# A change to a kernel

A Trainium2 kernel in raw Bass for eight cores. Each change is traced through the code before it is run; then its result is given, and at the end why.

## The inputs

From the reference program:

~~~python
D_MODEL = 1024
BATCH = 8
SEQ = 4096
DEPTH = 1
CTX_LEN = 256
GRID_W = 64
D_RNN = 1024
N_LRU_BLOCKS = 16
LRU_BLOCK = D_RNN // N_LRU_BLOCKS
CONV_W = 4
LRU_C = 8.0
N_HEADS = 16
HEAD_DIM = 64
D_NA = N_HEADS * HEAD_DIM
WIN_R = 8
WIN_C = 16
QBLK_C = 16
KBLK_C = 32
ROPE_BASE = 10000.0
N_EXPERTS = 16
D_EXPERT = 2048
EC_CAPACITY = 2
IN_SIZES = (D_RNN, D_RNN, D_NA, D_NA, D_NA, D_MODEL, D_MODEL)
N_IN = sum(IN_SIZES)
EPS = 1e-6
NEG_INF = -1e30
def setup_inputs(seed: int = 0) -> dict:
    key = jax.random.key(seed)
    ks = jax.random.split(key, 24)
    f32 = jnp.float32
    def nrm(k, shape, fan_in):
        return jax.random.normal(k, shape, f32) * (fan_in ** -0.5)
    def small(k, shape):
        return 0.02 * jax.random.normal(k, shape, f32)
    u = jax.random.uniform(ks[14], (DEPTH, 2, D_RNN), f32, minval=0.9, maxval=0.999)
    p = u ** (1.0 / LRU_C)
    lam = jnp.log(p) - jnp.log1p(-p)
    return {
        'x': jax.random.normal(ks[0], (BATCH, SEQ, D_MODEL), f32),
        'c': jax.random.normal(ks[1], (BATCH, D_MODEL), f32),
        'ctx': jax.random.normal(ks[2], (BATCH, CTX_LEN, D_MODEL), f32),
        'c_ctx': jax.random.normal(ks[3], (D_MODEL,), f32),
        'w_mod': nrm(ks[4], (DEPTH, D_MODEL, 6 * D_MODEL), D_MODEL),
        'b_mod': small(ks[5], (DEPTH, 6 * D_MODEL)),
        'w_in': nrm(ks[6], (DEPTH, D_MODEL, N_IN), D_MODEL),
        'b_in': small(ks[7], (DEPTH, N_IN)),
        'conv_w': nrm(ks[8], (DEPTH, CONV_W, D_RNN), CONV_W),
        'conv_b': small(ks[9], (DEPTH, D_RNN)),
        'lru_wa': nrm(ks[10], (DEPTH, 2, N_LRU_BLOCKS, LRU_BLOCK, LRU_BLOCK), LRU_BLOCK),
        'lru_ba': small(ks[11], (DEPTH, 2, D_RNN)),
        'lru_wi': nrm(ks[12], (DEPTH, 2, N_LRU_BLOCKS, LRU_BLOCK, LRU_BLOCK), LRU_BLOCK),
        'lru_bi': small(ks[13], (DEPTH, 2, D_RNN)),
        'lru_lambda': lam,
        'na_rpb': 0.1 * jax.random.normal(ks[15], (DEPTH, N_HEADS, 2 * WIN_R - 1, 2 * WIN_C - 1), f32),
        'w_proj_rnn': nrm(ks[16], (DEPTH, D_RNN, D_MODEL), D_RNN),
        'w_proj_na': nrm(ks[17], (DEPTH, D_NA, D_MODEL), D_NA),
        'w_out': nrm(ks[18], (DEPTH, D_MODEL, D_MODEL), D_MODEL),
        'w_router': nrm(ks[19], (DEPTH, D_MODEL, N_EXPERTS), D_MODEL),
        'w_exp_gate': nrm(ks[20], (DEPTH, N_EXPERTS, D_MODEL, D_EXPERT), D_MODEL),
        'w_exp_up': nrm(ks[21], (DEPTH, N_EXPERTS, D_MODEL, D_EXPERT), D_MODEL),
        'w_exp_down': nrm(ks[22], (DEPTH, N_EXPERTS, D_EXPERT, D_MODEL), D_EXPERT),
        'final_norm': 1.0 + small(ks[23], (D_MODEL,)),
    }
~~~

## The kernel

This version passes the check below. Parts that the changes do not touch are left out, as marked.

~~~python
import numpy as np
from contextlib import ExitStack
import concourse.bass as bass
import concourse.mybir as mybir
from concourse.bass_utils import run_bass_kernel_spmd
import ml_dtypes
F32 = mybir.dt.float32
BF16 = mybir.dt.bfloat16
I32 = mybir.dt.int32
U16 = mybir.dt.uint16
AF = mybir.ActivationFunctionType
ALU = mybir.AluOpType
D = 1024
NLAT = 4096
NCTX = 256
TE = NLAT + NCTX
# ... lines 17 to 25 left out
        self.off = SB_LO
    def sb(self, name, n, dtype=F32):
        size = {F32: 4, I32: 4, BF16: 2, U16: 2}[dtype]
        self.off = (self.off + 31) // 32 * 32
        t = self.nc.alloc_sbuf_tensor_at(name, [128, n], dtype, offset=self.off)
        self.off += n * size
        assert self.off <= SB_HI, (name, self.off)
        return t[:, :]
# ... lines 34 to 37 left out
    def wait_ge(self, sem, value):
        if value > self.seen.get(id(sem), 0):
            self.e.wait_ge(sem, value)
            self.seen[id(sem)] = value
def spans(n0, n1, step=512):
    return [(t, min(t + step, n1)) for t in range(n0, n1, step)]
def build_nc():
# ... lines 45 to 63 left out
    binv_d = din("bin_v", [128, D])
# ... lines 65 to 84 left out
    yrT_d = dscratch("yrT_s", [8, 128, 8, 512], BF16)
    ynT_d = dscratch("ynT_s", [8, 128, 8, 512], BF16)
    vall_d = dscratch("vall_s", [TE, 8 * 129], BF16)
    xn2_d = dscratch("xn2_s", [NLAT, D], BF16)
    modb_d = dscratch("modb_s", [128, 4096], F32)
    sg_d = dscratch("sg_s", [2, 8, 128, 8, 512], BF16)
    win_v = win_d.rearrange("(k p) n -> p k n", p=128)
    wmod_v = wmod_d.rearrange("(k p) j -> p k j", p=128)
    es = ExitStack()
    with es:
# ... lines 95 to 99 left out
        banks = [psum[:, 512 * i:512 * (i + 1)] for i in range(8)]
# ... lines 101 to 106 left out
        mem = Map(nc)
# ... lines 108 to 113 left out
        xnTv = xnT.rearrange("p (k t) -> p k t", k=8)
# ... lines 115 to 134 left out
        s_xin = ring("xin_in", 4)
# ... lines 136 to 148 left out
        def sp_prep(e, w):
# ... lines 150 to 155 left out
            for ti in range(34):
                src = ctx_d[ti * 128:(ti + 1) * 128, :] if ti < 2 else x_d[(ti - 2) * 128:(ti - 1) * 128, :]
# ... lines 158 to 234 left out
        def dve_prep(e, w):
# ... lines 236 to 249 left out
            for s_ in range(2):
                e.tensor_tensor(out=mpv[:, s_, :], in0=b6v[:, :, s_], in1=bmpp[:, 0:16], op=ALU.add).then_inc(d_rc, 1)
                w.wait_ge(d_rc, 3 + s_)
                e.tensor_scalar(out=mpv[:, s_, 8:16], in0=mpv[:, s_, 8:16], scalar1=1.0, scalar2=None, op0=ALU.add).then_inc(d_mp, 1)
            w.wait_ge(d_mp, 2)
            for ti in range(34):
# ... lines 256 to 264 left out
                for k in (4, 5, 6, 7):
                    hb = 1
                    w.wait_ge(p_tr, 2 * ti + hb + 1)
                    e.tensor_scalar(out=xnTv[:, k, ti * 128:(ti + 1) * 128], in0=banks[2 * (ti % 3) + hb][:, (k % 4) * 128:(k % 4 + 1) * 128],
                                    scalar1=mpv[:, s_, 8 + k:9 + k], scalar2=mpv[:, s_, k:k + 1],
                                    op0=ALU.mult, op1=ALU.add).then_inc(d_ev, 1)
                if ti in MOD_AT:
# ... lines 272 to 274 left out
                    e.tensor_tensor(out=modrow[0:2, o:o + 512], in0=banks[7][0:2, :], in1=bmrow[0:2, o:o + 512], op=ALU.add).then_inc(d_mod, 1)
            for n in (4, 5):
                w.wait_ge(p_bc, n + 1)
                e.tensor_scalar(out=modb[:, n * 512:(n + 1) * 512], in0=banks[6 + n % 2][:, :], scalar1=1.0, scalar2=None,
                                op0=ALU.add).then_inc(d_bc, 1)
# ... lines 280 to 290 stand in the diff
        cb = mem.sb("cb", 8)
        lb = mem.sb("lb", 32)
        lam = mem.sb("lam", 16)
# ... lines 294 to 299 stand in the diff
        NSG = 4
        SGT = [mem.sb("SGT%d" % i, 1024, BF16) for i in range(NSG)]
# ... lines 302 to 306 left out
        LTILES = spans(NCTX, TE)
# ... lines 308 to 310 left out
        p_lt, a_lt = sem("p_lru_tile"), sem("a_lru_tile")
        a_ex = sem("a_lru_exp")
        a_xcb = sem("a_xcb")
        d_cv, d_conv = sem("d_conv_step"), sem("d_conv")
        d_ix, d_ir, d_sc = sem("d_ixc"), sem("d_iroot"), sem("d_scan")
# ... lines 316 to 319 left out
        LT = {}
# ... lines 321 to 342 left out
        NB = 8
        def sum_chunk(t1):
            return max(t1 - NCTX - 1, 0) // 1024
        def sp_lru_consts(e, w):
            for (dst, src) in ((cw, convw_d), (cb, convb_d), (lb, lrub_d), (lam, lam_d), (binl, binpp_d)):
                e.dma_start(out=dst, in_=src).then_inc(s_lc, 16)
        def sp_lru(e, w):
            for i in range(64):
                u, t = divmod(2 * i, 8)
# ... lines 352 to 357 stand in the diff
            wlv = wl.rearrange("p (k n) -> p k n", k=8)
            if j:
                w.wait_ge(p_lt, LT["g", j - 1, 7] + 1)
            e.dma_start(out=wlv[:, :, 0:128], in_=win_v[:, :, j * 128:(j + 1) * 128]).then_inc(s_wl[j % 2], 16)
            e.dma_start(out=wlv[:, :, 128:256], in_=win_v[:, :, D + j * 128:D + (j + 1) * 128]).then_inc(s_wl[j % 2], 16)
        def load_wg4(e, w, j):
            w4v = wg4[j % 2].rearrange("p (g m) -> p g m", g=4)
            if j >= 2:
                w.wait_ge(p_lt, LT["z", j - 2, 1, 0, 8] + 1)
# ... lines 367 to 369 left out
        def load_wgc(e, w, u):
            if u >= 2:
                w.wait_ge(p_lt, LT["m", 8 * u - 9] + 1)
            e.dma_start(out=wgc[u % 2].rearrange("p (k n) -> p k n", k=8),
                        in_=win_v[:, :, 5 * D + u * 128:5 * D + (u + 1) * 128]).then_inc(s_wgc[u % 2], 16)
# ... lines 375 to 379 left out
        def pool_lru(e, w):
            load_wl(e, w, 1)
            for j in range(8):
                if j < 7:
                    load_wg4(e, w, j + 1)
                    load_wgc(e, w, 2 * j + 2)
# ... lines 386 to 391 stand in the diff
                    e.tensor_tensor(out=IB[1][:, c0:c1], in0=IB[0][:, c0:c1], in1=IB[1][:, c0:c1], op=ALU.add).then_inc(q_h, 1)
                w.wait_ge(d_yb, 4 * (j + 1))
                e.dma_start(out=yrT_d[:, :, j, :].rearrange("t p c -> p t c"),
                            in_=GY[j % 2].rearrange("p (t c) -> p t c", t=8)).then_inc(s_yr, 16)
            w.wait_ge(s_yr, 128)
        def pe_lru(e, w):
            def in_proj(j):
                wlv = wl.rearrange("p (k n) -> p k n", k=8)
                w.wait_ge(s_wl[j % 2], 32 * (j // 2 + 1))
                for kind, c0, tiles in (("x", 128, ETILES), ("g", 0, LTILES)):
                    for t, (t0, t1) in enumerate(tiles):
                        g = LT[kind, j, t]
                        w.wait_ge(a_lt, g - NB + 1)
# ... lines 405 to 407 left out
                        ins.then_inc(p_lt, 1)
            def merge_gate(n):
# ... lines 410 to 414 left out
                w.wait_ge(a_lt, g - NB + 1)
                for k in range(8):
                    ins = e.matmul(banks[g % NB][:, :], lhsT=wv[:, k, :], rhs=xnTv[:, k, t0:t1], start=(k == 0), stop=(k == 7))
                ins.then_inc(p_lt, 1)
            def gates(j, d_, a_):
                w4v = wg4[j % 2].rearrange("p (g m) -> p g m", g=4)
                w.wait_ge(s_wg4[j % 2], 64 * (j // 2 + 1))
                w.wait_ge(a_xcb, j + 1)
                for t, (t0, t1) in enumerate(ETILES):
                    g = LT["z", j, d_, a_, t]
                    w.wait_ge(a_lt, g - NB + 1)
                    e.matmul(banks[g % NB][:, 0:t1 - t0], lhsT=w4v[:, d_ * 2 + a_, :], rhs=XCB[:, t0:t1],
                             start=True, stop=True).then_inc(p_lt, 1)
# ... lines 428 to 436 left out
            for j in range(8):
                if j < 7:
                    in_proj(j + 1)
# ... lines 440 to 445 stand in the diff
            w.wait_ge(a_lc, 1)
            e.activation(out=cneg, in_=cneg, func=AF.Ln, bias=epsc[:, 1:2], scale=1.0).then_inc(a_lc, 1)
            def in_proj(j):
                w.wait_ge(d_conv, j)
                for t, (t0, t1) in enumerate(ETILES):
                    g = LT["x", j, t]
                    w.wait_ge(p_lt, g + 1)
                    e.activation(out=XIN[:, t0:t1], in_=banks[g % NB][:, 0:t1 - t0], func=AF.Identity,
                                 bias=binl[:, 8 + j:9 + j], scale=1.0).then_inc(a_lt, 1)
                w.wait_ge(s_yr, 16 * (j - 1))
                for t, (t0, t1) in enumerate(LTILES):
                    g = LT["g", j, t]
                    w.wait_ge(p_lt, g + 1)
                    e.activation(out=GY[j % 2][:, t0 - NCTX:t1 - NCTX], in_=banks[g % NB][:, 0:t1 - t0],
                                 func=AF.Gelu_apprx_tanh, bias=binl[:, j:j + 1], scale=1.0).then_inc(a_lt, 1)
            def merge_gate(n):
                g = LT["m", n]
                w.wait_ge(p_lt, g + 1)
                i, h = divmod(n, 2)
                w.wait_ge(s_sg[i % NSG], 16 * (i // NSG))
                e.activation(out=SGT[i % NSG][:, 512 * h:512 * h + 512], in_=banks[g % NB][:, :], func=AF.Sigmoid,
                             bias=binl[:, 40 + n // 8:41 + n // 8], scale=1.0).then_inc(a_lt, 1)
            def gates(j, d_, a_):
# ... lines 469 to 471 left out
                for t, (t0, t1) in enumerate(ETILES):
                    g = LT["z", j, d_, a_, t]
                    w.wait_ge(p_lt, g + 1)
                    if a_ and j:
                        w.wait_ge(q_h if d_ == 0 else d_yb, 4 * (j - 1) + sum_chunk(t1) + 1)
                    e.activation(out=dst[:, t0:t1], in_=banks[g % NB][:, 0:t1 - t0], func=AF.Sigmoid,
                                 bias=lbv[:, d_, a_, j:j + 1], scale=1.0).then_inc(a_lt, 1)
# ... lines 479 to 485 left out
            def exps(j, d_):
                w.wait_ge(d_lc, 2)
                w.wait_ge(a_lt, LT["z", j, d_, 0, 8] + 1)
# ... lines 489 to 512 left out
        def dve_lru(e, w):
# ... lines 514 to 518 left out
            def conv(j):
                w.wait_ge(a_lt, LT["x", j, 8] + 1)
                if j:
                    w.wait_ge(a_xcb, j)
                e.tensor_scalar(out=XC, in0=XIN, scalar1=cwv[:, j, 2:3], scalar2=cb[:, j:j + 1],
                                op0=ALU.mult, op1=ALU.add).then_inc(d_cv, 1)
                steps[0] += 1
                for kk in (0, 1, 3):
                    o = kk - 2
                    w.wait_ge(d_cv, steps[0])
                    for (s0, s1) in ((0, NCTX), (NCTX, TE)):
# ... lines 530 to 535 left out
                        elif kk == 3:
                            ins.then_inc(d_conv, 1)
# ... lines 538 to 540 left out
            def ixc(j):
                for d_ in range(2):
                    w.wait_ge(a_lt, LT["z", j, d_, 1, 8] + 1)
                    w.wait_ge(d_conv, j + 1)
                    e.tensor_tensor(out=IB[d_], in0=IB[d_], in1=XC, op=ALU.mult).then_inc(d_ix, 1)
            def scan(j, d_):
# ... lines 547 to 549 left out
                w.wait_ge(d_ix, 2 * (j + 1))
                e.tensor_tensor(out=Ib, in0=Ib, in1=XR, op=ALU.mult).then_inc(d_ir, 1)
                w.wait_ge(d_ir, n + 1)
                if d_ == 0:
                    e.tensor_tensor_scan(out=Ib, data0=AA, data1=Ib, initial=0.0, op0=ALU.mult, op1=ALU.add).then_inc(d_sc, 1)
                else:
                    e.tensor_tensor_scan(out=Ib[:, 0:NCTX][:, ::-1], data0=AA[:, 0:NCTX][:, ::-1], data1=Ib[:, 0:NCTX][:, ::-1],
                                         initial=0.0, op0=ALU.mult, op1=ALU.add).then_inc(d_cv, 1)
                    steps[0] += 1
                    w.wait_ge(d_cv, steps[0])
                    e.tensor_tensor_scan(out=Ib[:, NCTX:TE][:, ::-1], data0=AA[:, NCTX:TE][:, ::-1],
                                         data1=Ib[:, NCTX:TE][:, ::-1], initial=Ib[:, 0:1],
                                         op0=ALU.mult, op1=ALU.add).then_inc(d_sc, 1)
            conv(0)
            for j in range(8):
                ixc(j)
# ... lines 566 to 611 stand in the diff
        Wr = mem.sb("Wr", 8 * D, BF16)
        Wn = mem.sb("Wn", 8 * D, BF16)
        Wo = mem.sb("Wo", 8 * D, BF16)
        modb3 = mem.sb("modb3", 4096)
        wrt = mem.sb("wrt", 128)
        assert mem.off <= m_xnT
# ... lines 618 to 624 left out
        s_wq = ring("wq_in", 2)
        s_wv, s_bv, s_rpf = sem("wv_in"), sem("bv_in"), sem("rpf_in")
        s_cs = ring("cs_in", 2)
        q_one = sem("q_vones")
        q_z = sem("q_ebzero")
        p_qk, a_qk, p_rp = sem("p_qk"), sem("a_qk"), sem("p_rot")
        q_t1, d_t2, q_rope = sem("q_cos"), sem("d_sin"), sem("q_rope")
        a_rp = sem("a_bias")
        p_vp, d_vp = sem("p_v"), sem("d_v")
        s_vst = ring("v_out", 4)
        s_v = ring("v_in", 4)
        s_vc = ring("vc_in", 2)
# ... lines 637 to 682 left out
        for G in range(NU + 4):
# ... lines 684 to 690 left out
        for G in range(NU + 12):
            if rot_at(G) is not None:
                MISC.append(("r", rot_at(G)))
            if ytr_at(G) is not None:
                MISC.append(("y", ytr_at(G)))
        MISC_N = {job: i for i, job in enumerate(MISC)}
        def misc_free(w, job):
            i = MISC_N[job]
            if i:
                kind, n = MISC[i - 1]
                if kind == "r":
# ... lines 702 to 707 stand in the diff
            return (0, 1, 1, 2)[cb]
        def qk_tile(X):
            hp, i = divmod(X, 17)
            if i == 0:
                return hp, 1, 0, NCTX
            c, which = divmod(i - 1, 2)
            return hp, which, NCTX + 512 * c, NCTX + 512 * (c + 1)
        def sp_na(e, w):
            e.dma_start(out=binn, in_=binpp_d).then_inc(s_nc, 16)
            e.dma_start(out=rperm, in_=rperm_d).then_inc(s_nc, 16)
            def load_cs(k):
                c = k % 8
                w.wait_ge(d_t2, 2 * (k - 1))
                w.wait_ge(q_t1, 2 * (k - 1))
                e.dma_start(out=CS[k % 2][:, 0:512], in_=cos_d[:, c * 512:(c + 1) * 512]).then_inc(s_cs[k % 2], 16)
                e.dma_start(out=CS[k % 2][:, 512:1024], in_=sin_d[:, c * 512:(c + 1) * 512]).then_inc(s_cs[k % 2], 16)
            def load_rpf(i):
                w.wait_ge(a_rp, i)
                e.dma_start(out=rpf, in_=rpbg_d[i // 3, :, i % 3 * 576:(i % 3 + 1) * 576]).then_inc(s_rpf, 16)
            def load_vc(hp):
                w.wait_ge(p_pv, 32 * (hp - 1))
                e.dma_start(out=VC[hp % 2].rearrange("p (t c) -> p t c", t=2),
                            in_=vall_d[0:NCTX, hp * 129:(hp + 1) * 129].rearrange("(t p) c -> p t c", p=128)).then_inc(s_vc[hp % 2], 16)
            def load_v(q):
                hp, cb = divmod(q, 4)
                w.wait_ge(p_pv, 8 * (q - NVQ + 1))
                w.wait_ge(s_v[q % 4], 64 * (q // 4))
                src = vall_d[NCTX:TE, hp * 129:(hp + 1) * 129].rearrange("(g b k) c -> b k g c", b=4, k=64)
                for b in range(4):
                    e.dma_start(out=VT[q % NVQ][b * 32:(b + 1) * 32, :].rearrange("p (g c) -> p g c", g=16),
                                in_=src[b, kcol0(cb):kcol0(cb) + 32, :, :]).then_inc(s_v[q % 4], 16)
# ... lines 739 to 764 stand in the diff
                load_cs(k)
            load_rpf(6)
            for hp in range(8):
                for u in range(48):
                    G = 48 * hp + u
                    if u == 5 and hp:
                        w.wait_ge(d_yn, 8 * hp)
                        e.dma_start(out=ynT_d[:, :, hp - 1, :].rearrange("t p c -> p t c"),
                                    in_=YN.rearrange("p (t c) -> p t c", t=8)).then_inc(s_yn, 16)
# ... lines 774 to 779 left out
                    if u % 8 == 2 and 6 * hp + u // 8 + 7 < 48:
                        load_rpf(6 * hp + u // 8 + 7)
                    if G == 48 * 7 + 8:
                        w.wait_ge(p_qk, 136)
                        e.dma_start(out=modb3, in_=modb_d).then_inc(s_mb3, 16)
                        e.dma_start(out=wrt, in_=wrt_d).then_inc(s_wrt, 16)
            w.wait_ge(d_yn, 64)
            e.dma_start(out=ynT_d[:, :, 7, :].rearrange("t p c -> p t c"),
# ... lines 788 to 803 stand in the diff
                w.wait_ge(s_cs[k % 2], 32 * (k // 2 + 1))
                w.wait_ge(q_rope, n - 1)
                e.tensor_tensor(out=T1[n % 2], in0=QF[n % 2], in1=CS[k % 2][:, 0:512], op=ALU.mult).then_inc(q_t1, 1)
            def add(n):
                hp, i = divmod(n, 16)
                c, which = divmod(i, 2)
# ... lines 810 to 812 left out
                if which == 0:
                    e.tensor_tensor(out=QR[hp % 2][:, 512 * c:512 * (c + 1)], in0=T1[n % 2], in1=T2[n % 2], op=ALU.add).then_inc(q_rope, 1)
                else:
                    kv = KB[hp % 2].rearrange("p (b r c) -> p b r c", b=4, c=32)[:, :, 8 * c:8 * c + 8, :]
                    t1 = T1[n % 2].rearrange("p (r c) -> p r c", c=64)
                    t2 = T2[n % 2].rearrange("p (r c) -> p r c", c=64)
                    for cb in range(4):
                        k0 = kcol0(cb)
                        ins = e.tensor_tensor(out=kv[:, cb, :, :], in0=t1[:, :, k0:k0 + 32], in1=t2[:, :, k0:k0 + 32], op=ALU.add)
                    ins.then_inc(q_rope, 1)
            for n in range(16):
                cos(n)
# ... lines 825 to 837 stand in the diff
                    add(rot_done_at(G))
            w.wait_ge(p_qk, 136)
            for i, (dstv, src) in enumerate(((Wrv, wpr_d), (Wnv, wpn_d), (Wov, wout_d))):
                e.dma_start(out=dstv, in_=src.rearrange("(k p) n -> p k n", p=128)).then_inc(s_w3[i], 16)
        def pe_na(e, w):
            def qk_half(X, half):
                hp, which, t0, t1 = qk_tile(X)
                wv_ = wq[hp % 2].rearrange("p (k n) -> p k n", k=8)
                w.wait_ge(s_wq[hp % 2], 32 * (hp // 2 + 1))
                w.wait_ge(a_qk, X - 1)
                for k in range(4 * half, 4 * half + 4):
                    ins = e.matmul(banks[5 + X % 2][:, 0:t1 - t0], lhsT=wv_[:, k, which * 128:(which + 1) * 128],
                                   rhs=xnTv[:, k, t0:t1], start=(k == 0), stop=(k == 7))
                if half:
                    ins.then_inc(p_qk, 1)
            def rot(n):
                w.wait_ge(s_nc, 32)
# ... lines 855 to 868 stand in the diff
                b0 = 2 * (G % 2)
                Kv = KC[hp % 2]
                Kl = KB[hp % 2][:, 2048 * cb:2048 * (cb + 1)]
                Qv = QR[hp % 2].rearrange("p (r c) -> p r c", c=64)
# ... lines 873 to 892 left out
            def pv(q, T):
# ... lines 894 to 897 left out
                w.wait_ge(s_vc[hp % 2], 16 * (hp // 2 + 1))
# ... lines 899 to 920 left out
            def y_tr(F):
# ... lines 922 to 924 left out
                for t in range(4):
                    ins = e.transpose(bkv[:, t * 128:(t + 1) * 128], YB4[F % 2][:, t * 128:(t + 1) * 128], identb)
                ins.then_inc(p_yt, 1)
            for X in range(17):
                qk_half(X, 0)
# ... lines 930 to 938 stand in the diff
                if G + 1 < NU:
                    scores(G + 1)
                if G < NU and half_at(G) is not None:
                    qk_half(*half_at(G))
                if rot_at(G) is not None:
# ... lines 944 to 948 left out
        def act_na(e, w):
            w.wait_ge(s_nc, 32)
            def evac(X):
                hp, which, t0, t1 = qk_tile(X)
                bcol = (2 + which) * 8 + hp
                w.wait_ge(p_qk, X + 1)
# ... lines 955 to 964 left out
            def bias(i):
# ... lines 966 to 968 left out
                e.activation(out=expb[hp % 2][:, m * 576:(m + 1) * 576], in_=rpf, func=AF.Exp).then_inc(a_rp, 1)
            def es(G):
# ... lines 971 to 973 left out
                if kind == "c":
                    C = 4 * q + i
                    w.wait_ge(p_pv, 2 * C - 4)
                    e.activation(out=EC[C % 3].rearrange("p (h c) -> p h c", h=2), in_=sv, func=AF.Exp, scale=0.125).then_inc(a_es, 1)
# ... lines 978 to 989 left out
            for G in range(NU):
# ... lines 991 to 993 left out
                hp, u = divmod(G, 48)
                if u % 8 == 1 and hp < 7:
                    bias(6 * hp + 6 + u // 8)
        def dve_na(e, w):
            def sin(n):
                k = n // 2
                w.wait_ge(p_rp, n + 1)
# ... lines 1001 to 1017 stand in the diff
                ebv = EB[L % 5].rearrange("p (h c) -> p h c", h=2)
                tab = expb[hp % 2].rearrange("p (h t k c) -> p h t k c", h=2, t=3, k=3)[:, :, :, ctype(q % 4), :]
# ... lines 1020 to 1024 left out
                elif T == 7:
# ... lines 1026 to 1031 left out
            def norm(P):
# ... lines 1033 to 1039 left out
                yv = YB4[F % 2][:, 256 * i:256 * i + 256].rearrange("p (t h c) -> p t h c", t=2, h=2)
# ... lines 1041 to 1043 left out
            def yn(F):
                q, half = divmod(F, 2)
                hp, cb = divmod(q, 4)
                w.wait_ge(s_yn, 16 * hp)
# ... lines 1048 to 1057 stand in the diff
                if rot_done_at(G) is not None:
                    sin(rot_done_at(G))
                if local_at(G) is not None:
                    q, T = local_at(G)
                    bias_mult(8 * q + T)
                if norm_at(G) is not None:
# ... lines 1064 to 1066 left out
        mem.off = m_xnT
        yr = [mem.sb("yr%d" % i, 8 * 512, BF16) for i in range(2)]
        yn = [mem.sb("yn%d" % i, 8 * 512, BF16) for i in range(2)]
        sgr = [mem.sb("sgr%d" % i, 8 * 512, BF16) for i in range(2)]
        sgn = [mem.sb("sgn%d" % i, 8 * 512, BF16) for i in range(2)]
        M1 = [mem.sb("M1_%d" % i, 512) for i in range(2)]
        M2 = [mem.sb("M2_%d" % i, 512) for i in range(2)]
        MX = [mem.sb("MX%d" % i, 8 * 512, BF16) for i in range(2)]
# ... lines 1075 to 1082 left out
        sh2b = modb3[:, 1024:2048]
        sc2b = modb3[:, 2048:3072]
        wrtv = wrt.rearrange("p (k n) -> p k n", k=8)
# ... lines 1086 to 1091 stand in the diff
        a_q1, a_q2, d_q3, d_xq, q_xq, a_xqb = (sem(n) for n in ("a_q_sumsq", "a_q_root", "d_q_rstd", "d_xq", "q_xq", "a_xqb"))
        p_qt, a_qt, d_qt = sem("p_xqT"), sem("a_xqT"), sem("d_xqT")
        p_lg, a_lg, d_lr, d_aff = sem("p_logit"), sem("a_logit"), sem("d_esum"), sem("d_aff")
        def b_at(s, lag):
            return s - lag if 0 <= s - lag < 32 else None
        NSLOT = 40
        def sp_proj(e, w):
            def load_blk(tb):
# ... lines 1100 to 1107 stand in the diff
                ti = b_at(s, 2)
                if ti is not None:
                    w.wait_ge(d_x1, 2 * (ti - 1))
                    e.dma_start(out=xt[ti % 2], in_=x_d[ti * 128:(ti + 1) * 128, :]).then_inc(s_xt[ti % 2], 16)
                if s % 4 == 2 and 0 < s // 4 < 7:
                    load_blk(s // 4 + 1)
# ... lines 1114 to 1120 stand in the diff
                    Wp = Wrv if br == 0 else Wnv
                    w.wait_ge(s_w3[br], 16)
                    w.wait_ge(d_z, n - 3)
# ... lines 1124 to 1127 left out
            def out(ti):
                tb, s_ = divmod(ti, 4)
                mxv = MX[tb % 2].rearrange("p (k t) -> p k t", k=8)
                w.wait_ge(q_mx, 8 * (tb + 1))
                w.wait_ge(d_wo, 8)
                for hf in range(2):
# ... lines 1134 to 1137 left out
                    ins.then_inc(p_o, 1)
            def turn(ti):
                w.wait_ge(q_xq, ti + 1)
                w.wait_ge(a_lg, ti)
                w.wait_ge(d_qt, ti)
                for hb in range(2):
                    for kk in range(4):
                        ins = e.transpose(banks[6 + hb][:, kk * 128:(kk + 1) * 128],
                                          xq[ti % 3][:, (hb * 4 + kk) * 128:(hb * 4 + kk + 1) * 128], identf)
                    ins.then_inc(p_qt, 1)
            def logits(ti):
                xTv = xqT[ti % 2].rearrange("p (k t) -> p k t", k=8)
                w.wait_ge(s_wrt, 16)
                w.wait_ge(a_qt, ti + 1)
                w.wait_ge(d_qt, ti + 1)
                for k in range(8):
                    ins = e.matmul(banks[6][:, 0:16], lhsT=xTv[:, k, :], rhs=wrtv[:, k, :], start=(k == 0), stop=(k == 7))
                ins.then_inc(p_lg, 1)
            for s in range(NSLOT):
# ... lines 1157 to 1174 stand in the diff
                    gsrc = (sgr if br == 0 else sgn)[sl].rearrange("p (k t) -> p k t", k=8)
                    w.wait_ge(p_z, n + 1)
                    e.tensor_tensor(out=(M1 if br == 0 else M2)[c % 2], in0=banks[n % 4][:, :], in1=gsrc[:, c, :], op=ALU.mult).then_inc(d_z, 1)
            def resid(ti):
                xs = ti % 2
                w.wait_ge(s_xt[xs], 16 * (ti // 2 + 1))
                w.wait_ge(s_x1[xs], 16 * (ti // 2))
                w.wait_ge(a_q1, ti - 1)
                for hf in range(2):
                    w.wait_ge(p_o, 2 * ti + hf + 1)
                    e.tensor_tensor(out=x1[xs][:, hf * 512:(hf + 1) * 512], in0=banks[4 + hf][:, :],
                                    in1=xt[xs][:, hf * 512:(hf + 1) * 512], op=ALU.add).then_inc(d_x1, 1)
# ... lines 1187 to 1194 left out
            def turn(ti):
                w.wait_ge(p_qt, 2 * ti + 2)
                w.wait_ge(p_lg, ti - 1)
                e.tensor_copy(out=xqT[ti % 2][:, 512:1024], in_=banks[7][:, :]).then_inc(d_qt, 1)
            def affinity(ti):
                sb_ = stB[:, (ti % 8) * 2:(ti % 8) * 2 + 2]
                w.wait_ge(a_lg, ti + 1)
                e.reciprocal(out=sb_[:, 1:2], in_=sb_[:, 0:1]).then_inc(d_lr, 1)
                w.wait_ge(d_lr, ti + 1)
                e.tensor_scalar(out=affT[:, ti * 16:(ti + 1) * 16], in0=affT[:, ti * 16:(ti + 1) * 16], scalar1=sb_[:, 1:2],
# ... lines 1205 to 1216 stand in the diff
                    w.wait_ge(s_mb3, 16)
                    for k in (2 * s, 2 * s + 1):
# ... lines 1219 to 1239 stand in the diff
                    e.dma_start(out=out_d[ti * 128:(ti + 1) * 128, :], in_=x1[ti % 2]).then_inc(s_x1[ti % 2], 16)
                if b_at(s, 6) is not None:
                    ti = b_at(s, 6)
# ... lines 1243 to 1247 left out
        def act_proj(e, w):
            def sumsq(ti):
# ... lines 1250 to 1255 left out
                e.activation(out=sa[:, 1:2], in_=sa[:, 0:1], func=AF.Sqrt, bias=epsc[:, 0:1], scale=1.0 / D).then_inc(a_q2, 1)
# ... lines 1257 to 1261 left out
            def turn(ti):
                w.wait_ge(p_qt, 2 * ti + 1)
                w.wait_ge(p_lg, ti - 1)
                e.activation(out=xqT[ti % 2][:, 0:512], in_=banks[6][:, :], func=AF.Identity).then_inc(a_qt, 1)
            def expo(ti):
                sb_ = stB[:, (ti % 8) * 2:(ti % 8) * 2 + 2]
                w.wait_ge(p_lg, ti + 1)
                w.wait_ge(d_aff, ti - 7)
# ... lines 1270 to 1280 stand in the diff
        idxf = mem.sb("idxf", 64)
        idxi = mem.sb("idxi", 64, I32)
# ... lines 1283 to 1323 left out
        mem7.off = m_keep
# ... lines 1325 to 1330 left out
        mem7.off = max(mem7.off, mem.off)
# ... lines 1332 to 1343 left out
        def load_gu(e, w, ex, half):
            n = 2 * ex + half
            sl = n % 2
# ... lines 1347 to 1351 left out
        def load_d(e, w, ex, half):
            n = 2 * ex + half
            sl = n % 3
# ... lines 1355 to 1512 left out
        def pe_moe(e, w):
            def turn(ex, k):
                n = 8 * ex + k
                xev = XE[ex % 2].rearrange("p (s d) -> p s d", s=4)
                bkv = banks[k % 2].bitcast(BF16)
                w.wait_ge(s_xe[ex % 2], XE0 + 64 * (ex // 2 + 1))
                if k == 0:
                    w.wait_ge(d_slot, 3 * min(ex + 1, NE - 1) + 1)
                if k % 2:
                    w.wait_ge(d_xt, n // 2)
                else:
                    w.wait_ge(a_xt, n // 2)
                for s_ in range(4):
                    ins = e.transpose(bkv[:, s_ * 128:(s_ + 1) * 128], xev[:, s_, k * 128:(k + 1) * 128], identb)
                ins.then_inc(p_xt, 1)
            for k in range(8):
                turn(0, k)
            for ex in range(NE):
# ... lines 1531 to 1533 left out
                for f in range(16):
                    half, fc = divmod(f, 8)
# ... lines 1536 to 1612 left out
        mem.off = m_persist
        fnb = mem.sb("fnb", D)
        xo = [mem.sb("xo%d" % i, D) for i in range(8)]
        yo = [mem.sb("yo%d" % i, D) for i in range(4)]
# ... lines 1617 to 1623 stand in the diff
        d_yo, Y0 = d_xnf, 34
        def sp_final(e, w):
            e.dma_start(out=fnb, in_=fnb_d).then_inc(s_fn, 16)
            for ti in range(32):
                w.wait_ge(d_yo, Y0 + ti - 7)
                e.dma_start(out=xo[ti % 8], in_=out_d[ti * 128:(ti + 1) * 128, :]).then_inc(s_xo[ti % 8], 16)
            for i in range(4):
                w.wait_ge(s_yo[i], YO0 + 128)
        def act_final(e, w):
            for ti in range(32):
                w.wait_ge(s_xo[ti % 8], XO0[ti % 8] + 16 * (ti // 8 + 1))
                e.activation(out=junkf, in_=xo[ti % 8], func=AF.Square, accum_out=sf[:, ti:ti + 1]).then_inc(a_f1, 1)
                w.wait_ge(a_f1, F0 + ti + 1)
                e.activation(out=sf[:, 32 + ti:33 + ti], in_=sf[:, ti:ti + 1], func=AF.Sqrt, bias=epsc[:, 0:1], scale=1.0 / D).then_inc(a_f2, 1)
# ... lines 1638 to 1856 left out
~~~

## The check

Each version is built for the chip and then run in the instruction-level simulator with its race detector on. The run must end, and the outputs must be finite and agree with the reference within bounds. A version can fail by a data race, a semaphore race, a deadlock, NaN or inf, wrong values, a read of memory that it has not written, or a refusal by the build. The simulator fills memory that was never written with NaN and refuses most reads of bytes that still belong to an earlier tile.

## Change 1, to the kernel above

~~~diff
--- before.py
+++ after.py
@@ -280,11 +280,13 @@
         m_prep = mem.off
         mem.off = m_xnT
         XR = mem.sb("XR", TE)
+        m_xc = mem.off
         XC = mem.sb("XC", TE)
         AA = mem.sb("AA", TE)
         IB = [mem.sb("I0", TE), mem.sb("I1", TE)]
         XCB = mem.sb("XCB", TE, BF16)
         GY = [mem.sb("GY%d" % i, NLAT, BF16) for i in range(2)]
+        m_xin2 = mem.off
         XIN = mem.sb("XIN", TE, BF16)
         assert mem.off >= m_prep
         cw = mem.sb("cw", 32)
@@ -294,6 +296,8 @@
         cneg = mem.sb("cneg", 16)
         cneg2 = mem.sb("cneg2", 16)
         binl = mem.sb("binl", 56)
+        mem.off = (mem.off + 31) // 32 * 32
+        m_wl = mem.off
         wl = mem.sb("wl", 8 * 256, BF16)
         wg4 = [mem.sb("wg4_%d" % i, 4 * 128, BF16) for i in range(2)]
         wgc = [mem.sb("wgc%d" % i, 8 * 128, BF16) for i in range(2)]
@@ -352,6 +356,10 @@
                 w.wait_ge(a_lt, LT["m", 2 * i + 1] + 1)
                 e.dma_start(out=sg_d[u // 8, t:t + 2, :, u % 8, :].rearrange("t p c -> p t c"),
                             in_=SGT[i % NSG].rearrange("p (t c) -> p t c", t=2)).then_inc(s_sg[i % NSG], 16)
+            w.wait_ge(d_conv, 8)
+            e.dma_start(out=bvb, in_=binv_d).then_inc(s_bv, 16)
+            for j in range(NV2):
+                store_v(e, w, j)
             for i in range(NSG):
                 w.wait_ge(s_sg[i], 16 * 16)
         def load_wl(e, w, j):
@@ -386,6 +394,15 @@
                     load_wgc(e, w, 2 * j + 3)
                 if j < 6:
                     load_wl(e, w, j + 2)
+                if j == 7:
+                    w.wait_ge(p_lt, LT["g", 7, 7] + 1)
+                    load_wq(e, w, 0)
+                    w.wait_ge(d_conv, 8)
+                    for i in range(4):
+                        e.memset(VS[i], 1.0).then_inc(q_one, 1)
+                    w.wait_ge(a_xcb, 8)
+                    w.wait_ge(d_ix, 16)
+                    e.dma_start(out=WVv, in_=win_v[:, :, 4 * D:5 * D]).then_inc(s_wv, 16)
                 w.wait_ge(d_sc, 2 * (j + 1))
                 for c in range(4):
                     c0, c1 = NCTX + 1024 * c, NCTX + 1024 * (c + 1)
@@ -440,6 +457,8 @@
                 gates(j, 1, 0)
                 if j < 7:
                     block_gates(j + 1)
+            for j in range(NV2):
+                v_proj(e, w, j)
         def act_lru(e, w):
             w.wait_ge(s_lc, 80)
             e.activation(out=cneg, in_=lam, func=AF.Exp, scale=-1.0).then_inc(a_lc, 1)
@@ -566,46 +585,55 @@
                 scan(j, 0)
                 if j < 7:
                     conv(j + 1)
+                else:
+                    for v in range(8):
+                        v_evac(e, w, v)
                 scan(j, 1)
                 w.wait_ge(a_lt, LT["g", j, 7] + 1)
                 for c in range(4):
+                    if j == 7:
+                        v_evac(e, w, 8 + 2 * c)
+                        v_evac(e, w, 9 + 2 * c)
                     c0, c1 = NCTX + 1024 * c, NCTX + 1024 * (c + 1)
                     w.wait_ge(q_h, 4 * j + c + 1)
                     gy = GY[j % 2][:, 1024 * c:1024 * (c + 1)]
                     e.tensor_tensor(out=gy, in0=IB[1][:, c0:c1], in1=gy, op=ALU.mult).then_inc(d_yb, 1)
+            for v in range(16, NV2):
+                v_evac(e, w, v)
         mem.off = m_xnT
+        CS = [mem.sb("CS%d" % i, 1024) for i in range(2)]
         binn = mem.sb("binn", 56)
         rperm = mem.sb("rperm", 128, BF16)
-        CS = [mem.sb("CS%d" % i, 1024) for i in range(2)]
+        NVQ = 5
+        VT = [mem.sb("VT%d" % i, 16 * 129, BF16) for i in range(NVQ)]
+        expb = [mem.sb("expb%d" % i, 2 * 1728, BF16) for i in (1, 0)][::-1]
+        QR = [mem.sb("QR%d" % i, NLAT, BF16) for i in range(2)]
+        KB = [mem.sb("KB%d" % i, 4 * 2048, BF16) for i in range(2)]
+        KC = [mem.sb("KC%d" % i, NCTX, BF16) for i in range(2)]
+        VC = [mem.sb("VC%d" % i, 2 * 129, BF16) for i in range(2)]
+        T1 = [mem.sb("T1_%d" % i, 512) for i in range(2)]
+        T2 = [mem.sb("T2_%d" % i, 512) for i in range(2)]
+        QF = [mem.sb("QF0", 512, BF16)]
+        assert mem.off <= m_xin2
+        mem.off = m_xin2
+        YN = mem.sb("YN", NLAT, BF16)
+        QF.append(mem.sb("QF1", 512, BF16))
+        RD = mem.sb("RD", 8)
+        assert mem.off <= m_wl
+        mem.off = m_wl
         wq = [mem.sb("wq%d" % i, 8 * 256, BF16) for i in range(2)]
-        QR = [mem.sb("QR%d" % i, NLAT, BF16) for i in range(2)]
-        KC = [mem.sb("KC%d" % i, NCTX, BF16) for i in range(2)]
-        KB = [mem.sb("KB%d" % i, 4 * 2048, BF16) for i in range(2)]
-        NVQ = 5
-        m_vt = mem.off
-        VT = [mem.sb("VT%d" % i, 16 * 129, BF16) for i in range(NVQ)]
-        VC = [mem.sb("VC%d" % i, 2 * 129, BF16) for i in range(2)]
-        expb = [mem.sb("expb%d" % i, 2 * 1728, BF16) for i in range(2)]
-        rpf = mem.sb("rpf", 576)
-        m_eb = mem.off
         EB = [mem.sb("EB%d" % i, 1024, BF16) for i in range(5)]
         EC = [mem.sb("EC%d" % i, 1024, BF16) for i in range(3)]
-        QF = [mem.sb("QF%d" % i, 512, BF16) for i in range(2)]
-        T1 = [mem.sb("T1_%d" % i, 512) for i in range(2)]
-        T2 = [mem.sb("T2_%d" % i, 512) for i in range(2)]
-        RD = mem.sb("RD", 8)
+        rpf = mem.sb("rpf", 576)
         YB4 = [mem.sb("YB4_%d" % i, 512, BF16) for i in range(2)]
-        m_yn = mem.off
-        YN = mem.sb("YN", NLAT, BF16)
-        mem.off = m_vt + 4128
+        mem.off = m_xin2
+        bvb = mem.sb("bvb", 1024)
+        VS = [mem.sb("VS%d" % i, 516, BF16) for i in range(4)]
+        assert mem.off <= m_xin2 + 8704
+        mem.off = m_xc
         WV = mem.sb("WV", 8 * 1024, BF16)
-        assert mem.off <= m_vt + NVQ * 4128
-        mem.off = m_eb
-        bvb = mem.sb("bvb", 1024)
-        mem.off = m_yn
-        VS = [mem.sb("VS%d" % i, 516, BF16) for i in range(4)]
-        assert mem.off <= m_yn + 8192
         WVv = WV.rearrange("p (k n) -> p k n", k=8)
+        NV2 = 20
         mem.off = m_persist
         affT = mem.sb("affT", 32 * 16)
         m_aff = mem.off
@@ -702,6 +730,45 @@
                     w.wait_ge(d_t2, n + 1)
                 else:
                     w.wait_ge(d_yn, n + 1)
+        def v_bank(j):
+            return (len(LT) + j) % NB if j < NV2 else j % 4
+        def v_jobs(X):
+            return range(NV2 + X * (68 - NV2) // 17, NV2 + (X + 1) * (68 - NV2) // 17)
+        def load_wq(e, w, hp):
+            wv_ = wq[hp % 2].rearrange("p (k n) -> p k n", k=8)
+            w.wait_ge(p_qk, 17 * (hp - 1))
+            for i_, base in enumerate((2 * D, 3 * D)):
+                e.dma_start(out=wv_[:, :, i_ * 128:(i_ + 1) * 128],
+                            in_=win_v[:, :, base + hp * 128:base + (hp + 1) * 128]).then_inc(s_wq[hp % 2], 16)
+        def store_v(e, w, j):
+            half, ti = divmod(j, 34)
+            w.wait_ge(d_vp, j + 1)
+            e.dma_start(out=vall_d[ti * 128:(ti + 1) * 128, half * 516:(half + 1) * 516], in_=VS[j % 4]).then_inc(s_vst[j % 4], 16)
+        def v_proj(e, w, j):
+            half, ti = divmod(j, 34)
+            w.wait_ge(s_wv, 16)
+            if j < NV2:
+                w.wait_ge(a_lt, min(len(LT) + j - NB + 1, len(LT)))
+                w.wait_ge(d_vp, j - NB + 1)
+            elif j < NV2 + 4:
+                w.wait_ge(d_vp, NV2)
+            else:
+                w.wait_ge(d_vp, j - 3)
+            for k in range(8):
+                ins = e.matmul(banks[v_bank(j)], lhsT=xnTv[:, k, ti * 128:(ti + 1) * 128], rhs=WVv[:, k, half * 512:(half + 1) * 512],
+                               start=(k == 0), stop=(k == 7))
+            ins.then_inc(p_vp, 1)
+        def v_evac(e, w, j):
+            half = j // 34
+            w.wait_ge(s_bv, 16)
+            w.wait_ge(q_one, 4)
+            w.wait_ge(p_vp, j + 1)
+            w.wait_ge(s_vst[j % 4], 16 * (j // 4))
+            vsv = VS[j % 4].rearrange("p (n c) -> p n c", n=4)
+            pvv = banks[v_bank(j)].rearrange("p (n h c) -> p n h c", n=4, h=2)
+            bvv = bvb[:, half * 512:(half + 1) * 512].rearrange("p (n h c) -> p n h c", n=4, h=2)
+            e.tensor_tensor(out=vsv[:, :, 0:64], in0=pvv[:, :, 0, :], in1=bvv[:, :, 0, :], op=ALU.add)
+            e.tensor_tensor(out=vsv[:, :, 65:129], in0=pvv[:, :, 1, :], in1=bvv[:, :, 1, :], op=ALU.add).then_inc(d_vp, 1)
         def kcol0(cb):
             return min(max(16 * cb - 8, 0), 32)
         def ctype(cb):
@@ -739,26 +806,22 @@
             for k in range(2):
                 load_cs(k)
             load_rpf(0)
-            e.dma_start(out=bvb, in_=binv_d).then_inc(s_bv, 16)
-            for k in range(2, 8):
-                load_cs(k)
-                if k > 2:
-                    load_rpf(k - 2)
-            def store_v(j):
-                half, ti = divmod(j, 34)
-                w.wait_ge(d_vp, j + 1)
-                e.dma_start(out=vall_d[ti * 128:(ti + 1) * 128, half * 516:(half + 1) * 516], in_=VS[j % 4]).then_inc(s_vst[j % 4], 16)
-            for j in range(68):
-                store_v(j)
-                if j == 40:
+            for X in range(17):
+                if X % 2 == 0 and 4 <= X < 16:
+                    load_cs(X // 2)
+                if X % 3 == 0 and X:
+                    load_rpf(X // 3)
+                for j in v_jobs(X):
+                    store_v(e, w, j)
+                if X == 7:
                     for i in range(4):
                         w.wait_ge(s_vst[i], 16 * (9 if i < 2 else 8))
                     load_vc(0)
                     load_v(0)
+                    load_v(1)
             for i in range(4):
                 w.wait_ge(s_vst[i], 16 * 17)
             w.wait_ge(p_vp, 68)
-            load_v(1)
             load_v(2)
             load_v(3)
             for k in range(8, 10):
@@ -788,16 +851,6 @@
                         in_=YN.rearrange("p (t c) -> p t c", t=8)).then_inc(s_yn, 16)
             w.wait_ge(s_yn, 128)
         def pool_na(e, w):
-            def load_wq(hp):
-                wv_ = wq[hp % 2].rearrange("p (k n) -> p k n", k=8)
-                w.wait_ge(p_qk, 17 * (hp - 1))
-                for i_, base in enumerate((2 * D, 3 * D)):
-                    e.dma_start(out=wv_[:, :, i_ * 128:(i_ + 1) * 128],
-                                in_=win_v[:, :, base + hp * 128:base + (hp + 1) * 128]).then_inc(s_wq[hp % 2], 16)
-            load_wq(0)
-            e.dma_start(out=WVv, in_=win_v[:, :, 4 * D:5 * D]).then_inc(s_wv, 16)
-            for i in range(4):
-                e.memset(VS[i], 1.0).then_inc(q_one, 1)
             def cos(n):
                 k = n // 2
                 w.wait_ge(a_qk, 17 * (n // 16) + n % 16 + 2)
@@ -825,13 +878,13 @@
                 if n:
                     add(n - 1)
             add(15)
-            load_wq(1)
+            load_wq(e, w, 1)
             w.wait_ge(d_vp, 68)
             for i in range(5):
                 e.memset(EB[i], 0.0).then_inc(q_z, 1)
             for G in range(NU):
                 if G % 48 == 2 and G // 48 < 6:
-                    load_wq(G // 48 + 2)
+                    load_wq(e, w, G // 48 + 2)
                 if rot_at(G) is not None:
                     cos(rot_at(G))
                 if rot_done_at(G) is not None:
@@ -855,14 +908,6 @@
                 w.wait_ge(a_qk, 17 * (n // 16) + n % 16 + 2)
                 misc_free(w, ("r", n))
                 e.matmul(banks[7], lhsT=rperm, rhs=QF[n % 2], start=True, stop=True).then_inc(p_rp, 1)
-            def v_proj(j):
-                half, ti = divmod(j, 34)
-                w.wait_ge(s_wv, 16)
-                w.wait_ge(d_vp, j - 3)
-                for k in range(8):
-                    ins = e.matmul(banks[j % 4], lhsT=xnTv[:, k, ti * 128:(ti + 1) * 128], rhs=WVv[:, k, half * 512:(half + 1) * 512],
-                                   start=(k == 0), stop=(k == 7))
-                ins.then_inc(p_vp, 1)
             def scores(G):
                 hp, q, kind, i = unit(G)
                 cb = q % 4
@@ -930,9 +975,9 @@
                 qk_half(X, 1)
                 if X >= 2:
                     rot(X - 2)
+                for j in v_jobs(X):
+                    v_proj(e, w, j)
             rot(15)
-            for j in range(68):
-                v_proj(j)
             w.wait_ge(d_vp, 68)
             scores(0)
             for G in range(NU + 12):
@@ -1001,17 +1046,6 @@
                 w.wait_ge(s_cs[k % 2], 32 * (k // 2 + 1))
                 w.wait_ge(q_rope, n - 1)
                 e.tensor_tensor(out=T2[n % 2], in0=banks[7], in1=CS[k % 2][:, 512:1024], op=ALU.mult).then_inc(d_t2, 1)
-            def v_evac(j):
-                half = j // 34
-                w.wait_ge(s_bv, 16)
-                w.wait_ge(q_one, 4)
-                w.wait_ge(p_vp, j + 1)
-                w.wait_ge(s_vst[j % 4], 16 * (j // 4))
-                vsv = VS[j % 4].rearrange("p (n c) -> p n c", n=4)
-                pvv = banks[j % 4].rearrange("p (n h c) -> p n h c", n=4, h=2)
-                bvv = bvb[:, half * 512:(half + 1) * 512].rearrange("p (n h c) -> p n h c", n=4, h=2)
-                e.tensor_tensor(out=vsv[:, :, 0:64], in0=pvv[:, :, 0, :], in1=bvv[:, :, 0, :], op=ALU.add)
-                e.tensor_tensor(out=vsv[:, :, 65:129], in0=pvv[:, :, 1, :], in1=bvv[:, :, 1, :], op=ALU.add).then_inc(d_vp, 1)
             def bias_mult(L):
                 q, T = divmod(L, 8)
                 hp = q // 4
@@ -1048,10 +1082,12 @@
                 w.wait_ge(p_yt, F + 1)
                 out = YN.rearrange("p (r c) -> p r c", c=64)[:, 32 * half:32 * half + 32, 16 * cb:16 * cb + 16]
                 e.tensor_copy(out=out, in_=banks[7].bitcast(BF16)[:, 0:512].rearrange("p (r c) -> p r c", c=16)).then_inc(d_yn, 1)
-            for n in range(16):
-                sin(n)
-            for j in range(68):
-                v_evac(j)
+            for X in range(17):
+                if X >= 2:
+                    sin(X - 2)
+                for j in v_jobs(X):
+                    v_evac(e, w, j)
+            sin(15)
             for i in range(4):
                 w.wait_ge(s_vst[i], 16 * 17)
             for G in range(NU + 12):
@@ -1086,6 +1122,7 @@
         d_wo = sem("d_wout")
         s_blk = ring("blk_in", 2)
         s_xt = ring("xt_in", 2)
+        s_sgb, SGB0 = s_vc, 64
         p_z, d_z, q_mx = sem("p_z"), sem("d_z"), sem("q_mix")
         p_o, d_x1 = sem("p_out"), sem("d_x1")
         s_x1, s_xn2 = ring("x1_out", 2), ring("xn2_out", 2)
@@ -1100,8 +1137,10 @@
                 sl = tb % 2
                 w.wait_ge(p_z, 16 * (tb - 1))
                 w.wait_ge(d_z, 16 * (tb - 1))
-                for buf, src in ((yr[sl], yrT_d), (yn[sl], ynT_d), (sgr[sl], sg_d[0]), (sgn[sl], sg_d[1])):
+                for buf, src in ((yr[sl], yrT_d), (yn[sl], ynT_d)):
                     e.dma_start(out=buf.rearrange("p (k t) -> p k t", k=8), in_=src[tb]).then_inc(s_blk[sl], 16)
+                for buf, src in ((sgr[sl], sg_d[0]), (sgn[sl], sg_d[1])):
+                    e.dma_start(out=buf.rearrange("p (k t) -> p k t", k=8), in_=src[tb]).then_inc(s_sgb[sl], 16)
             load_blk(0)
             load_blk(1)
             for s in range(NSLOT):
@@ -1114,7 +1153,7 @@
         def pe_proj(e, w):
             def z(tb, c):
                 sl = tb % 2
-                w.wait_ge(s_blk[sl], 64 * (tb // 2 + 1))
+                w.wait_ge(s_blk[sl], 32 * (tb // 2 + 1))
                 for br in range(2):
                     n = 16 * tb + 2 * c + br
                     ysrc = (yr if br == 0 else yn)[sl].rearrange("p (k t) -> p k t", k=8)
@@ -1157,18 +1196,18 @@
                 tb, p = divmod(s, 4)
                 if tb < 8:
                     z(tb, 2 * p)
-                if b_at(s, 8) is not None:
-                    logits(b_at(s, 8))
+                if b_at(s, 7) is not None:
+                    turn(b_at(s, 7))
                 if tb < 8:
                     z(tb, 2 * p + 1)
                 if b_at(s, 4) is not None:
                     out(b_at(s, 4))
                 if b_at(s, 7) is not None:
-                    turn(b_at(s, 7))
+                    logits(b_at(s, 7))
         def dve_proj(e, w):
             def mix(tb, c):
                 sl = tb % 2
-                w.wait_ge(s_blk[sl], 64 * (tb // 2 + 1))
+                w.wait_ge(s_sgb[sl], SGB0 + 32 * (tb // 2 + 1))
                 w.wait_ge(q_mx, 8 * tb + c - 1)
                 for br in range(2):
                     n = 16 * tb + 2 * c + br
@@ -1205,12 +1244,15 @@
                                 scalar2=None, op0=ALU.mult).then_inc(d_aff, 1)
             for s in range(NSLOT + 1):
                 tb, p = divmod(s, 4)
+                if tb < 8:
+                    mix(tb, 2 * p)
                 if b_at(s, 5) is not None:
                     norm(b_at(s, 5))
+                if b_at(s, 7) is not None:
+                    turn(b_at(s, 7))
                 if b_at(s, 8) is not None:
-                    turn(b_at(s, 8))
+                    affinity(b_at(s, 8))
                 if tb < 8:
-                    mix(tb, 2 * p)
                     mix(tb, 2 * p + 1)
                 if s < 4:
                     w.wait_ge(s_w3[2], 16)
@@ -1219,21 +1261,22 @@
                         e.tensor_tensor(out=Wov[:, k, :], in0=Wov[:, k, :], in1=modb3[:, 0:1024], op=ALU.mult).then_inc(d_wo, 1)
                 if b_at(s, 4) is not None:
                     resid(b_at(s, 4))
-                if b_at(s, 9) is not None:
-                    affinity(b_at(s, 9))
         def pool_proj(e, w):
+            def mix(tb, c):
+                mxv = MX[tb % 2].rearrange("p (k t) -> p k t", k=8)
+                w.wait_ge(p_o, 8 * (tb - 1))
+                w.wait_ge(d_z, 16 * tb + 2 * c + 2)
+                e.tensor_tensor(out=mxv[:, c, :], in0=M1[c % 2], in1=M2[c % 2], op=ALU.add).then_inc(q_mx, 1)
             for s in range(NSLOT):
                 tb, p = divmod(s, 4)
+                if tb < 8:
+                    mix(tb, 2 * p)
                 if b_at(s, 5) is not None:
                     ti = b_at(s, 5)
                     w.wait_ge(d_xq, ti + 1)
                     e.tensor_tensor(out=xq[ti % 3], in0=xq[ti % 3], in1=sh2b, op=ALU.add).then_inc(q_xq, 1)
                 if tb < 8:
-                    mxv = MX[tb % 2].rearrange("p (k t) -> p k t", k=8)
-                    w.wait_ge(p_o, 8 * (tb - 1))
-                    for c in (2 * p, 2 * p + 1):
-                        w.wait_ge(d_z, 16 * tb + 2 * c + 2)
-                        e.tensor_tensor(out=mxv[:, c, :], in0=M1[c % 2], in1=M2[c % 2], op=ALU.add).then_inc(q_mx, 1)
+                    mix(tb, 2 * p + 1)
                 if b_at(s, 4) is not None:
                     ti = b_at(s, 4)
                     w.wait_ge(d_x1, 2 * ti + 2)
@@ -1270,11 +1313,11 @@
                 e.activation(out=affT[:, ti * 16:(ti + 1) * 16], in_=banks[6][:, 0:16], func=AF.Exp, accum_out=sb_[:, 0:1]).then_inc(a_lg, 1)
             for s in range(NSLOT + 1):
                 if b_at(s, 8) is not None:
-                    turn(b_at(s, 8))
+                    expo(b_at(s, 8))
+                if b_at(s, 7) is not None:
+                    turn(b_at(s, 7))
                 if b_at(s, 5) is not None:
                     cast(b_at(s, 5))
-                if b_at(s, 8) is not None:
-                    expo(b_at(s, 8))
                 if b_at(s, 4) is not None:
                     sumsq(b_at(s, 4))
         mem.off = m_aff
@@ -1617,7 +1660,7 @@
         junkf = mem.sb("junkf", D)
         sf = mem.sb("sf", 64)
         s_fn = sem("fn_in")
-        s_xo, XO0 = s_xin + s_blk + s_xt, (144, 144, 128, 128, 256, 256, 256, 256)
+        s_xo, XO0 = s_xin + s_blk + s_xt, (144, 144, 128, 128, 128, 128, 256, 256)
         s_yo, YO0 = s_wm, 48
         a_f1, a_f2, F0 = a_ss, a_rs, 34
         d_f3, F3 = d_rc, 36
~~~

### Trace

1. The diff, in order.
 - Allocation: marks `m_xc`, `m_xin2`, `m_wl`.
 - `sp_lru`: `bvb` load and V stores 0..19.
 - `pool_lru`, j=7: `load_wq(0)`, `VS` memsets, `WV` load.
 - `pe_lru` / `dve_lru`: `v_proj` and `v_evac` 0..19 at the end of the LRU phase.
 - NA map laid out again; `QF` split in two; `bvb`, `VS`, `WV` at new offsets.
 - Helpers hoisted: `load_wq`, `store_v`, `v_proj`, `v_evac`; new: `v_bank`, `v_jobs`.
 - `sp_na`, `pool_na`, `pe_na`, `dve_na`: V jobs 20..67 run between the 17 QK tiles.
 - Projection: `s_blk` split into `s_blk` and `s_sgb`; `turn`, `logits`, `expo`, `affinity` and `mix` reordered.
 - Final: `XO0` constants.

2. LRU map, in bytes from `m_xnT` (TE=4352).
 - XR 0..17408, XC 17408..34816 (`m_xc`=17408), AA ..52224, I0 ..69632, I1 ..87040.
 - XCB ..95744, GY ..112128 (`m_xin2`=112128), XIN ..120832.
 - cw, cb, lb, lam, cneg, cneg2, binl: 128+32+128+64+64+64+224=704, to 121536 (`m_wl`).
 - wl ..125632, wg4 ..127680, wgc ..131776, SGT ..139968.

3. Early loads in the LRU phase. `WV` takes 17408..33792, inside XC. The pool waits `d_conv` 8, `a_xcb` 8 and `d_ix` 16 before the DMA. Those cover the conv writes, the XCB copy and both `ixc` reads; closed. `wq[0]` is exactly wl, 121536..125632, and `w.wait_ge(p_lt, LT["g", 7, 7] + 1)` follows the last wl matmul. `VS` and `bvb` lie in XIN, and both writers wait `d_conv` 8, after the last conv.

4. Can the LRU tail deadlock? DVE's `v_evac(0)` needs `s_bv`, `q_one` and `p_vp` 1. The pool reaches its memsets and the `WV` load before `w.wait_ge(d_sc, ...)` for j=7, and the last of its waits before that load is for `d_ix` 16, which DVE posts in `ixc(7)` before `scan(7,0)`. SP needs all merge gates evacuated by ACT. DVE evacuates 0..7 after `scan(7,0)`, and `v_proj(8)` waits `d_vp` 1. The full ACT and PE order is left out in part; no printed line closes a cycle. Banks run on as `(len(LT)+j)%8` with `a_lt` at `len(LT)-7+j`, capped at `len(LT)`: consistent.

5. NA map.
 - CS 0..8192, binn and rperm ..8672, VT 8672..29312, expb1 29312..36224, expb0 ..43136.
 - QR ..59520, KB ..92288, KC ..93312, VC ..94372, rounded to 94400; T1 ..98496, T2 ..102592, QF0 ..103616. The assert against 112128 holds.
 - YN 112128..120320, QF1 120320..121344, RD 121344..121376, at most 121536: the assert holds.
 - wq 121536..129728, EB ..139968, EC ..146112, rpf ..148416, YB4 ..150464.
 - VT0 and VT1 end at 16928, below WV. VT2 overlaps WV and is loaded after `w.wait_ge(p_vp, 68)`; closed.

6. `VS`, exactly. `bvb` is 112128..116224. Each `VS` is 516 bf16 = 1032 bytes, rounded to 1056 between starts: VS0 116224, VS1 117280, VS2 118336, VS3 119392..120424. The assert permits up to 120832. Question: does VS3 meet QF1, which starts at 120320? Yes: bytes 120320..120424 belong to both, 104 bytes. In VS3 these are elements 464..515, in the last head's columns, which `vsv[:, :, 65:129]` writes. In QF1 they are columns 0..51. The assert bounds VS by the XIN size rather than by YN's end.

7. Are both alive together? `v_jobs(0)`=20,21; `v_jobs(1)`=22,23,24; `v_jobs(2)`=25..27; `v_jobs(4)`=31..33; the last trip, X=16, ends at 67. Jobs with j%4==3 (23, 27, 31, ... 67) write VS3 on DVE, and an SP DMA reads it. QF1 holds rotation n=1,3,...: `rot(n)` reads `QF[n % 2]` after `a_qk` n+2, so tile X=2 (n=1) is evacuated by ACT into QF1. PE and the pool (`cos`) then read it. Both live through the 17-tile loop.

8. Does a wait order the first pair, ACT evac(2) into QF1 against `v_evac(23)` and `store_v(23)`? ACT waits `p_qk` 3. PE posts it after qk(2), which follows `v_proj` 22, 23, 24. `v_proj(24)` takes the `else` branch, `w.wait_ge(d_vp, j - 3)` = 21, so only evacuations 0..20 are known done. qk(2) also waits `a_qk` 1, an ACT count. Nothing there implies `d_vp` 24 or `s_vst[3]`. Lines 955 to 964 of `evac` are left out. The diff does not touch them, and the printed waits are on `p_qk` and `s_nc`; no printed line on ACT names `d_vp` or `s_vst`. `v_evac(23)` itself waits `s_bv`, `q_one`, `p_vp` 24 and `s_vst[3]` 80: none concerns ACT or QF1.

9. A middle trip: X=4 writes QF1 for n=3. Before qk(4), `v_proj(30)` implies `d_vp` 27, so evacuations through 26 only. Evacuation 27 and its DMA read remain unordered with the QF1 write. In the other direction, `v_evac(31)` has no wait on `q_t1` or `p_rp` for n=3, so it may overwrite QF1 columns while PE's `rot(3)` or the pool reads them. DVE runs `sin(2)` before job 31, which says nothing of n=3. The Trainium skill states that engines have independent instruction streams synchronized only by semaphores, so these accesses are not ordered.

10. The rest of NA. CS load k=2 at X=4 waits `d_t2` 2, posted by sin(1) at DVE X=3; k=7 at X=14 waits `d_t2` 12, from sin(11) at X=13. No cycle. At X=7 SP has issued stores through 41; each slot's next store follows an evacuation that waited for the earlier store, so the 9- and 8-store waits are not met by mixed increments. Banks 0..3 serve V, 5 and 6 QK, 7 rotation; jobs 20..23 wait `d_vp` 20. Clean.

11. Projection and final counts. `s_vc` gets four 16s per slot, so `SGB0`=64 fits; `s_blk` now totals 32×4=128, matching `XO0`. `turn(ti)` waits `a_lg` ti, and `logits(ti)` waits `a_qt` and `d_qt`, so bank 6 is drained between uses. ACT does `expo(ti-1)` before `turn(ti)`, matching PE's order. The pool's `mix` at block tb needs `p_o` 8(tb-1), posted by slot 4tb-1. Clean.

12. Weighing. One fault stands: VS3 and QF1 share 104 bytes while ACT, DVE, PE, the pool and DMA use them with no ordering, first at X=2 against job 23. Depending on timing, key columns or V values would also be wrong. The missing order is present on every schedule, so the forecast is that the race detector reports it first.

Verdict before the run: it fails with a data race (chance of passing: 4 in 100).

### Result

The version was refused by the build.

~~~text
AssertionError: SBUF tensor EC1_130 at offset=229088 size=2048 overflows SBUF (231136 > 229376)
  line 1896, in kernel: nc = build_nc()
  line 626, in build_nc: EC = [mem.sb("EC%d" % i, 1024, BF16) for i in range(3)]
  line 30, in sb: t = self.nc.alloc_sbuf_tensor_at(name, [128, n], dtype, offset=self.off)
~~~

## Trying a fix

The build places `EC1` at 229088; its 2048 bytes end at 231136, above 229376. Trace step 5 puts `EC1` 142016 bytes from `m_xnT`, so `m_xnT` is 87072. The new map starts `wq` at `m_wl`, leaving at most 20768 bytes there for 28928 bytes of `wq`, `EB`, `EC`, `rpf` and `YB4`: at least 8160 too many. The repair must move at least that much. The gap from `QF0` at 103616 to `m_xin2` at 112128 has 8512 bytes; `EC` and `rpf` need 8448, so moving them keeps the early `wq[0]` load in place. The same map also gives `VS3` and `QF1` 104 common bytes, as step 6 found. Starting `QF1` at `m_xin2 + 8320` separates them, and the `VS` assert should use that bound.

~~~diff
--- before.py
+++ after.py
@@ -615,7 +615,10 @@
         T2 = [mem.sb("T2_%d" % i, 512) for i in range(2)]
         QF = [mem.sb("QF0", 512, BF16)]
+        EC = [mem.sb("EC%d" % i, 1024, BF16) for i in range(3)]
+        rpf = mem.sb("rpf", 576)
         assert mem.off <= m_xin2
         mem.off = m_xin2
         YN = mem.sb("YN", NLAT, BF16)
+        mem.off = m_xin2 + 8320
         QF.append(mem.sb("QF1", 512, BF16))
         RD = mem.sb("RD", 8)
@@ -624,11 +627,9 @@
         wq = [mem.sb("wq%d" % i, 8 * 256, BF16) for i in range(2)]
         EB = [mem.sb("EB%d" % i, 1024, BF16) for i in range(5)]
-        EC = [mem.sb("EC%d" % i, 1024, BF16) for i in range(3)]
-        rpf = mem.sb("rpf", 576)
         YB4 = [mem.sb("YB4_%d" % i, 512, BF16) for i in range(2)]
         mem.off = m_xin2
         bvb = mem.sb("bvb", 1024)
         VS = [mem.sb("VS%d" % i, 516, BF16) for i in range(4)]
-        assert mem.off <= m_xin2 + 8704
+        assert mem.off <= m_xin2 + 8320
         mem.off = m_xc
         WV = mem.sb("WV", 8 * 1024, BF16)
~~~

`EC` and `rpf` end at 112064, below 112128. `YB4` ends at 142016, absolute 229088, a bound `EC0` already passed. `VS3` ends at 120424 before `QF1` at 120448, and `RD` ends at 121504, below `m_wl`. The moved buffers reuse `GY` bytes, as `QF0` and `T2` would; this likely rests on a left-out barrier between phases. The main risk is a second fault in the early V work or the reordered projection. Chance of passing: 77 in 100.

The patched version passed the check.

The run confirms that the whole patch passes; the patched version was not run on a chip. It cures the overflow, adds no waits and gives up no part of the change. The `QF1` hunk was not tested alone, so that a race needed it is not proven. The phase barrier in the forecast is a guess at left-out lines. Four of the five `EB` buffers, 8192 bytes, would fit below `m_xin2` in place of `EC` and `rpf`.

## Why change 1 failed

The rule is the build's: every SBUF tensor, at the address its map gives it, has to end inside SBUF. Before the change the attention buffers were packed back to back from `m_xnT` and ended 141792 bytes into the map, inside the limit. Pinning groups at `m_xin2` and `m_wl` added 8672 bytes, a hole of 8512 before the first mark and one of 160 before the second, and none of the asserts between the marks bounds the group at `m_wl`.

On a chip. The build refuses this version, so no program exists and nothing reaches a chip.

The trace in hindsight. Step 5 computed "EC ..146112, rpf ..148416, YB4 ..150464" and stopped there. It tested only the asserts at `m_xin2` and `m_wl` and never set the last total against SBUF, although `sb` asserts `self.off <= SB_HI`.

The value of `SB_HI` and the start of the map are left out, so the printed lines did not settle the fit. They did give a warning: the removed allocation list sums to 141792 and the LRU map, as far as it is printed, ends at 139968, while the new map reaches 150464. Fit should have been named as an open risk.

Steps 6 to 9 found a real overlap of `VS3` and `QF1`. The patched version does not have it. Whether the race detector would have reported it was not run. Step 12 erred in saying "One fault stands", since the overflow stood as well, and in ranking the race first: a refused build comes before any race.

To carry over. When a change pins buffers at fixed marks inside an older map, add up the last group's end plus everything allocated below the map against the SBUF size; where the start is not shown, compare the end with that of the map that passed. Asserts between the marks do not bound that group, and the holes before the marks are lost unless buffers are placed in them.
